# A change to a kernel

A Trainium2 kernel in raw Bass for eight cores. Each change is traced through the code before it is run; then its result is given, and at the end why.

## The inputs

From the reference program:

~~~python
D_MODEL = 1024
BATCH = 4
SEQ = 4096
DEPTH = 1
HEAD_DIM = 64
HEADS_PER_GROUP = 8
DILATION_GROUPS = ((128, 1), (512, 4), (2048, 16))
N_GROUPS = len(DILATION_GROUPS)
ATTN_QKV_WIDTH = N_GROUPS * HEADS_PER_GROUP * HEAD_DIM
ATTN_OUT_WIDTH = HEADS_PER_GROUP * HEAD_DIM
BAND_BLOCK = 128
ROPE_THETA = 10000.0
LRU_WIDTH = 1024
LRU_BLOCKS = 16
LRU_BLOCK_WIDTH = LRU_WIDTH // LRU_BLOCKS
CONV_WIDTH = 4
LRU_C = 8.0
N_BRANCHES = 2
SPLIT_SIZES = (ATTN_QKV_WIDTH, ATTN_QKV_WIDTH, ATTN_QKV_WIDTH, ATTN_OUT_WIDTH,
               LRU_WIDTH, LRU_WIDTH, N_BRANCHES * D_MODEL)
IN_WIDTH = sum(SPLIT_SIZES)
SPLIT_POINTS = [int(v) for v in np.cumsum(SPLIT_SIZES)[:-1]]
DEEPNORM_ALPHA = (2.0 * DEPTH) ** 0.25
DEEPNORM_BETA = (8.0 * DEPTH) ** -0.25
LN_EPS = 1e-5
NEG_INF = -1e30
def setup_inputs(seed: int = 0) -> dict:
    key = jax.random.key(seed)
    ks = jax.random.split(key, 16)
    L, D = DEPTH, D_MODEL
    x = jax.random.normal(ks[0], (BATCH, SEQ, D), jnp.float32)
    w_in = jax.random.normal(ks[1], (L, D, IN_WIDTH), jnp.float32) * D ** -0.5
    v_lo, v_hi = 2 * ATTN_QKV_WIDTH, 3 * ATTN_QKV_WIDTH
    col_scale = jnp.ones((IN_WIDTH,), jnp.float32).at[v_lo:v_hi].set(DEEPNORM_BETA)
    w_in = w_in * col_scale
    b_in = 0.02 * jax.random.normal(ks[2], (L, IN_WIDTH), jnp.float32)
    conv_w = jax.random.normal(ks[3], (L, CONV_WIDTH, LRU_WIDTH), jnp.float32) * CONV_WIDTH ** -0.5
    conv_b = 0.02 * jax.random.normal(ks[4], (L, LRU_WIDTH), jnp.float32)
    lru_wr = jax.random.normal(ks[5], (L, LRU_BLOCKS, LRU_BLOCK_WIDTH, LRU_BLOCK_WIDTH), jnp.float32) * LRU_BLOCK_WIDTH ** -0.5
    lru_br = 0.02 * jax.random.normal(ks[6], (L, LRU_WIDTH), jnp.float32)
    lru_wi = jax.random.normal(ks[7], (L, LRU_BLOCKS, LRU_BLOCK_WIDTH, LRU_BLOCK_WIDTH), jnp.float32) * LRU_BLOCK_WIDTH ** -0.5
    lru_bi = 0.02 * jax.random.normal(ks[8], (L, LRU_WIDTH), jnp.float32)
    a_c = jax.random.uniform(ks[9], (L, LRU_WIDTH), jnp.float32, 0.9, 0.999)
    a0 = a_c ** (1.0 / LRU_C)
    lru_lambda = jnp.log(a0) - jnp.log1p(-a0)
    w_attn_proj = jax.random.normal(ks[10], (L, ATTN_OUT_WIDTH, D), jnp.float32) * ATTN_OUT_WIDTH ** -0.5 * DEEPNORM_BETA
    w_lru_proj = jax.random.normal(ks[11], (L, LRU_WIDTH, D), jnp.float32) * LRU_WIDTH ** -0.5 * DEEPNORM_BETA
    w_out = jax.random.normal(ks[12], (L, D, D), jnp.float32) * D ** -0.5 * DEEPNORM_BETA
    b_out = 0.02 * jax.random.normal(ks[13], (L, D), jnp.float32)
    ln_gain = 1.0 + 0.02 * jax.random.normal(ks[14], (L, D), jnp.float32)
    ln_bias = 0.02 * jax.random.normal(ks[15], (L, D), jnp.float32)
    return {"x": x, "w_in": w_in, "b_in": b_in, "conv_w": conv_w, "conv_b": conv_b,
            "lru_wr": lru_wr, "lru_br": lru_br, "lru_wi": lru_wi, "lru_bi": lru_bi,
            "lru_lambda": lru_lambda, "w_attn_proj": w_attn_proj, "w_lru_proj": w_lru_proj,
            "w_out": w_out, "b_out": b_out, "ln_gain": ln_gain, "ln_bias": ln_bias}
~~~

## The kernel

This version passes the check below. Parts that the changes do not touch are left out, as marked.

~~~python
import contextlib
import numpy as np
import concourse.bass as bass
import concourse.mybir as mybir
from concourse.bass_utils import run_bass_kernel_spmd
F32 = mybir.dt.float32
BF16 = mybir.dt.bfloat16
AF = mybir.ActivationFunctionType
ALU = mybir.AluOpType
NT = 2048
ALPHA = 2.0 ** 0.25
LN_EPS = 1e-5
DILS = (1, 4, 16)
C_BIN, C_CW, C_CB, C_BR, C_BI, C_LAM, C_FLAG, C_ONE, C_MHALF, C_MONE, NCST = 0, 72, 104, 112, 120, 128, 136, 137, 138, 139, 140
D_HBIN, D_HBR, D_HBI, D_HSC, D_SC1, D_FBU, D_TMP, NCST2 = 0, 72, 80, 88, 96, 104, 112, 128
B_ID, B_PM, B_ONES, B_MASK, NCB = 0, 128, 256, 320, 1344
GROUP_HALO = {1: 128, 4: 512, 16: 2048}
def unit_slots(u):
    p, g = u // 3, u % 3
    d = DILS[g]
    out = []
    for j in range(4):
        if g == 0:
            out.append(("s", u, 36 + p, 4 + j, 0, 512))
        out += [("k", u, 12 + 4 * g + p, 4 + j, 0, 512), ("q", u, 4 * g + p, 4 + j, 0, 512)]
    if d == 16:
        out += [("k", u, 12 + 4 * g + p, j, 0, 512) for j in range(4)]
    else:
        out.append(("k", u, 12 + 4 * g + p, 3, 512 - GROUP_HALO[d], GROUP_HALO[d]))
    out += [("v", u, 24 + 4 * g + p, 4 * b, 4) for b in range(d // 4)] if d > 1 else [("v", u, 24 + p, 0, 1)]
    out += [("v", u, 24 + 4 * g + p, d + 4 * b, 4) for b in range(4)]
    return out
def schedule():
    ev = []
    at = 0
    for u in range(12):
        slots = unit_slots(u)
        n = len(slots)
        for i, slot in enumerate(slots):
            ev.append((float(at + i), slot))
            if u:
                ev += [(at + i + 0.1, ("step", u - 1, k)) for k in range(9) if k * n // 9 == i]
        at += n
    ev += [(at + 2.0 * k, ("step", 11, k)) for k in range(9)]
    first, pitch = 18.2, (at - 16.0) / 32
    for t in range(32):
        b = first + pitch * t
        if t % 4 == 0:
            ev.append((b - 0.1, ("dg", t // 4)))
        ev += [(b, ("u", t)), (b + 3, ("c", t)), (b + 5.5, ("r", t)), (b + 5.5, ("i", t)), (b + 6.5, ("e", t)), (b + 6.5, ("ic", t))]
        if t % 4 == 3:
            ev.append((b + 7.5, ("sq", t // 4)))
            ev += [(b + 9.0 + 1.5 * j, ("h", t - 3 + j)) for j in range(4)]
    base = at + 3.0
    for s in range(42):
        b = base + 4 * s
        mid = []
        if 0 <= s - 1 < 32:
            mid.append(("c", 32 + s - 1))
        if s < 32:
            mid.append(("u", 32 + s))
        if 0 <= s - 7 < 32:
            mid.append(("g", 32 + s - 7))
        if 0 <= s - 2 < 32:
            mid += [("r", 32 + s - 2), ("i", 32 + s - 2), ("e", 32 + s - 2)]
        if s % 4 == 0 and s < 32:
            mid.append(("dg", 8 + s // 4))
        if 0 <= s - 6 < 32:
            mid += [("z", 32 + s - 6), ("h", 32 + s - 6)]
        if 0 <= s - 2 < 32:
            mid.append(("ic", 32 + s - 2))
            if (s - 2) % 4 == 3:
                mid.append(("sq", 8 + (s - 2) // 4))
        if 4 <= s < 8:
            mid.append(("fin", s - 4))
        ev += [(b + 0.2 * i, m) for i, m in enumerate(mid)]
    return [e for _, e in sorted(ev, key=lambda pe: pe[0])]
EV = schedule()
PEKINDS = "skqvucriz"
SLOTS = [e for e in EV if e[0] in PEKINDS]
LAST_STEP = EV.index(("step", 11, 8))
N_PJ3 = sum(e[0] in PEKINDS for e in EV[:LAST_STEP])
AT = {e[:2]: n for n, e in enumerate(SLOTS) if e[0] in "ucriz"}
def chunk_of(e):
    if e[0] in "skqv":
        return e[2], 0
    if e[0] in "uz":
        return (40 if e[0] == "u" else 48) + (e[1] // 4) % 8, e[1] // 32
    return None
LOADS, BUF = [], {}
_first, _last = {}, {}
for _n, _e in enumerate(SLOTS):
    _key = ("bd", _e[1] // 4) if _e[0] in "ri" else chunk_of(_e)
    if _key is not None:
        _first.setdefault(_key, _n)
        _last[_key] = _n
_rings = ([], [], [])
for _key in sorted(_first, key=lambda key: _first[key]):
    _r = 2 if _key[0] == "bd" else 1 if 40 <= _key[0] < 48 and _key[1] == 0 else 0
    _size, _i = (4, 1, 2)[_r], len(_rings[_r])
    _done = _last[_rings[_r][_i - _size]] if _i >= _size else -1
    BUF[_key] = ((0, 4, 6)[_r] + _i % _size, _i // _size + 1)
    LOADS.append((_first[_key], BUF[_key][0], _key, _done))
    _rings[_r].append(_key)
PIECES, PIECE, PLAST = [], [], []
for _e in SLOTS:
    if _e[0] in "kq":
        if not PIECES or PIECES[-1] != _e[3:6]:
            PIECES.append(_e[3:6])
            PLAST.append(0)
        PIECE.append(len(PIECES) - 1)
        PLAST[-1] = len(PIECE)
UPIECE = [min(p for p, e in zip(PIECE, [e for e in SLOTS if e[0] in "kq"]) if e[1] == u) for u in range(12)]
def build():
    nc = bass.Bass("TRN2", target_bir_lowering=False)
    dt = lambda name, shape, kind="ExternalInput": nc.dram_tensor(name, shape, F32, kind=kind).ap()
    xT_d = dt("xT", [8, 128, 4096])
    xres_d = dt("xres", [16, 128, 1024])
    win_d = dt("win", [72, 128, 1024])
    cst_d = dt("cst", [128, NCST])
    cb_d = dt("cb", [128, NCB])
    vb_d = dt("vb", [12, 128, 128])
    tab_d = dt("tab", [8, 128, 1024])
    bd_d = dt("bd", [8, 128, 256])
    wap_d = dt("wap", [4, 128, 1024])
    wlp_d = dt("wlp", [8, 128, 1024])
    wo_d = dt("wo", [8, 128, 1024])
    bc_d = dt("bc", [3, 128, 1024])
    y_d = dt("y", [16, 128, 1024], kind="ExternalOutput")
    with contextlib.ExitStack() as st:
        sem = lambda name: st.enter_context(nc.semaphore(name))
        sb = lambda name, shape, dtp: st.enter_context(nc.sbuf_tensor("s_" + name, shape, dtp))
        ps = lambda name, shape, dtp: st.enter_context(nc.psum_tensor(name, shape, dtp))
        XT = sb("XT", [128, 8 * 4096], BF16)
        XTv = XT[:].rearrange("p (k t) -> p k t", k=8)
        AG = sb("AG", [128, 4 * NT], BF16)
        AGv = AG[:].rearrange("p (k t) -> p k t", k=4)
        cst = sb("cst", [128, NCST], F32)
        cst2 = sb("cst2", [128, NCST2], F32)
        CB = sb("CB", [128, NCB], BF16)
        NW = 6
        wbfs = sb("wbf", [128, NW * 1024], BF16)
        wbf = [wbfs[:, 1024 * i:1024 * i + 1024] for i in range(NW)]
        ARENA_F = 28688
        arena = sb("arena", [128, ARENA_F], F32)
        pA = [ps("pA%d" % i, [128, 512], F32) for i in range(2)]
        pB = ps("pB", [128, 512], F32)
        pSS = ps("pSS", [128, 1024], F32)
        pS = [pSS[:, 512 * i:512 * i + 512] for i in range(2)]
        pX = ps("pX", [128, 512], F32)
        pY = ps("pY", [128, 512], F32)
        pT = ps("pT", [128, 1024], BF16)
        pT32 = pT[:].bitcast(F32)
        XY = [pX[:, 0:512], pY[:, 0:512]]
        PJ = [pA[0][:, 0:512], pA[1][:, 0:512], pT32, pB[:, 0:512]]
        P8 = PJ + [pS[0], pS[1], pX[:, 0:512], pY[:, 0:512]]
        BANK = [n % 4 if n < N_PJ3 else (n - N_PJ3) % 8 for n in range(len(SLOTS))]
        BEFORE = [max([m for m in range(max(0, n - 12), n) if BANK[m] == BANK[n]], default=-1) for n in range(len(SLOTS))]
        class Carver:
            def __init__(self, off=0):
                self.off = off
            def f32(self, n):
                a = arena[:, self.off:self.off + n]
                self.off += n
                assert self.off <= ARENA_F, self.off
                return a
            def bf16(self, n):
                return self.f32(n // 2).bitcast(BF16)
# ... lines 169 to 171 left out
        ones64 = CB[:, B_ONES:B_ONES + 64]
        mask = lambda at: CB[:, B_MASK + at:B_MASK + at + 512]
        xcols = lambda kc, lo, cols: XTv[:, kc, lo:lo + cols]
        cv = Carver()
        ACC = cv.f32(4096)
        ACCv = ACC.rearrange("p (a t) -> p a t", a=2)
        NTB = 3
        TB = [cv.f32(1024) for _ in range(NTB)]
# ... lines 180 to 182 left out
        NKS = 2
# ... lines 184 to 186 left out
        sgt = cv.f32(512)
        vb = cv.f32(128)
        KM = [cv.bf16(2048) for _ in range(2)]
        KH = [cv.bf16(GROUP_HALO[d]) for d in DILS]
        QT = [cv.bf16(2048) for _ in range(2)]
        VM = [cv.bf16(2048) for _ in range(2)]
        VH = [cv.bf16(128 * d) for d in DILS]
        PP = [cv.bf16(1024) for _ in range(2)]
        def v_tile(u, tile):
            d = DILS[u % 3]
            return VH[u % 3][:, 128 * tile:128 * tile + 128] if tile < d else VM[u % 2][:, 128 * (tile - d):128 * (tile - d) + 128]
        def by_residue(ap, d, s, m0, m1):
            return ap[:, m0:m1] if d == 1 else ap.rearrange("p (m r) -> p r m", r=d)[:, s, m0:m1]
        def x_keys(kc, d, tile):
            if tile < d:
                s, t0 = tile, 2048 - 128 * d
            else:
                s, blk = (tile - d) // (16 // d), (tile - d) % (16 // d)
                t0 = 2048 + 128 * d * blk
            return by_residue(XTv[:, kc, :], d, s, t0 // d, t0 // d + 128)
        def acc_view(d, c):
            if d == 1:
                return ACCv[:, :, 256 * c:256 * c + 256]
            if d == 4:
                return ACCv.rearrange("p a (m r) -> p a r m", r=4)[:, :, c // 2, 256 * (c % 2):256 * (c % 2) + 256]
            return ACCv.rearrange("p a (m r) -> p a r m", r=16)[:, :, 2 * c:2 * c + 2, :]
        def xy_view(bank, d):
            return bank.rearrange("p (a r m) -> p a r m", a=2, r=2) if d == 16 else bank.rearrange("p (a t) -> p a t", a=2)
        cv = Carver(20480)
        UO = 8
# ... lines 217 to 219 left out
        DG = cv.bf16(4 * 128)
        BD = [cv.bf16(256) for _ in range(2)]
# ... lines 222 to 225 left out
        HG = cv.bf16(8 * NT)
# ... lines 227 to 233 left out
        WG = lambda i: XTv[:, i // 2, 1024 * (i % 2):1024 * (i % 2) + 1024]
        cv = Carver()
        WAP = cv.bf16(4096)
        WLP = [cv.bf16(4096), set0[0].bitcast(BF16)]
        WO = [set0[1].bitcast(BF16), set0[2].bitcast(BF16)]
# ... lines 239 to 248 left out
        YA, YB, OUT = [pX, pS[0]], [pY, pS[1]], [(pB[:, 0:512], pT32)]
        TAIL = [(pB[:, 0:512], pT32), (pA[0][:, 0:512], pA[1][:, 0:512]), (pX[:, 0:512], pY[:, 0:512]), (pS[0][:, 0:512], pS[1][:, 0:512])]
# ... lines 251 to 258 left out
        XORDER = (4, 5, 6, 7, 3, 2, 1, 0)
        d_cst = sem("d_cst")
        d_tab = [sem("d_tab%d" % i) for i in range(NTB)]
        d_vb = sem("d_vb")
        s_const = sem("s_const")
        s_lam = sem("s_lam")
        s_pj = sem("s_pj")
        s_ev = sem("s_ev")
        s_vk = sem("s_vk")
        s_sgz = sem("s_sgz")
        s_sg = sem("s_sg")
# ... lines 270 to 283 left out
        s_dg = sem("s_dg")
        s_c = sem("s_c")
        s_th = sem("s_th")
        s_ti = sem("s_ti")
        s_A = sem("s_A")
        s_M = sem("s_M")
        s_sq = sem("s_sq")
        s_ic = sem("s_ic")
        s_mm = sem("s_mm")
        s_h = sem("s_h")
        s_hi = sem("s_hi")
        s_zt = sem("s_zt")
        s_zz = sem("s_zz")
        s_hg = sem("s_hg")
        s_gA = sem("s_gA")
        s_gB = sem("s_gB")
        s_thA = sem("s_thA")
        s_thB = sem("s_thB")
        s_ya = sem("s_ya")
        s_yb = sem("s_yb")
        s_m1 = sem("s_m1")
        s_m2 = sem("s_m2")
        s_mg = sem("s_mg")
        d_bc = [sem("d_bc%d" % i) for i in range(3)]
        d_row = [sem("d_row%d" % i) for i in range(4)]
        d_y = [sem("d_y%d" % i) for i in range(4)]
        s_xb = sem("s_xb")
        s_o = sem("s_o")
        s_ysum = sem("s_ysum")
        s_bn = sem("s_bn")
        s_ag = sem("s_ag")
        s_ve = sem("s_ve")
        s_rs = sem("s_rs")
        s_yg = sem("s_yg")
        s_yo = sem("s_yo")
        NCONST = 5
        N_PJ = len(SLOTS)
        N_ROPE = len(PIECE)
        N_V = sum(e[0] == "v" for e in SLOTS)
        ROPES = [sum(e[0] in "kq" and e[1] <= u for e in SLOTS) for u in range(12)]
        VS = [sum(e[0] == "v" and e[1] <= u for e in SLOTS) for u in range(12)]
        HALO_DONE = 1 + max(n for n, e in enumerate(SLOTS) if e == ("u", 31) or (e[0] == "v" and e[3] < DILS[e[1] % 3]))
        pj = lambda kind, t: AT[kind, t] + 1
        MRG_END = [(s_thA, 32), (s_thB, 32), (s_m1, 32), (s_m2, 32)]
        def u_by_act(t):
            return t < 32 or t % 2 == 1
        def done_u(t):
            if t < 32:
                return s_ua, t + 1
            return (s_ua, 32 + (t - 31) // 2) if t % 2 else (s_u, (t - 30) // 2)
        def done_c(t):
            return (s_ca, t + 1) if t < 32 else (s_c, t - 31)
        def set_before(t):
            if t < 32:
                return t - 4
            return -1 if 36 <= t < 40 else t - 4 if t < 36 else t - 8
        def done_acc(step):
            u, c = step // 8, step % 8
            if u % 3 == 0:
                return s_acc0, 8 * (u // 3) + c + 1
            return s_acc, 16 * (u // 3) + 8 * (u % 3 - 1) + c + 1
        def sp_program(sp):
            sp.dma_start(out=cst[:], in_=cst_d[:, :]).then_inc(d_cst, 16)
            def piece(p):
                tile, lo, cols = PIECES[p]
                if p >= NTB:
                    sp.wait_ge(s_rope, PLAST[p - NTB])
                both = lambda ap: ap.rearrange("p (a c) -> p a c", a=2)[:, :, lo:lo + cols]
                sp.dma_start(out=both(TB[p % NTB]), in_=both(tab_d[tile])).then_inc(d_tab[p % NTB], 16)
            def pieces(lo, hi):
                for p in range(lo, hi):
                    if p < NTB:
                        sp.wait_ge(d_x[4 + p], 16)
                    piece(p)
                    if p - 3 in UPIECE:
                        u = UPIECE.index(p - 3)
                        if u:
                            sp.wait_ge(s_vk, VS[u - 1])
                        sp.dma_start(out=vb, in_=vb_d[u]).then_inc(d_vb, 16)
            pieces(0, 2)
            done, ev, i = 2, 0, 0
            for e in SLOTS:
                ev += e[0] in "skq"
                if e[0] not in ("k", "q"):
                    continue
                cols = e[5]
                sp.wait_ge(s_ev, ev)
                if i >= NKS:
                    sp.wait_ge(s_t2, i - NKS + 1)
                for b in range(2):
                    sp.dma_start(out=ks[i % NKS][b:128:2, 0:cols], in_=kn[i % NKN][1 - b:128:2, 0:cols]).then_inc(d_sw[i % NKS], 16)
                upto = done
                while upto < len(PIECES) and (upto < NTB or PLAST[upto - NTB] <= i - 1):
                    upto += 1
                pieces(done, upto)
                done = upto
                i += 1
            sp.wait_ge(s_hg, 32)
            sp.wait_ge(s_zz, 32)
            sp.wait_ge(s_h, 64)
            sp.wait_ge(s_ic, 64)
            sp.wait_ge(s_pj, N_PJ)
            for tt in range(4):
                sp.dma_start(out=row[tt], in_=xres_d[tt]).then_inc(d_row[tt], 16)
            for i in range(3):
                sp.dma_start(out=bcb[i], in_=bc_d[i]).then_inc(d_bc[i], 16)
            for tt in range(16):
                sp.wait_ge(s_yo, tt + 1)
                sp.dma_start(out=y_d[tt], in_=row[tt % 4]).then_inc(d_y[tt % 4], 16)
                if tt + 4 < 16:
                    sp.wait_ge(d_y[tt % 4], 16 * (tt // 4 + 1))
                    sp.dma_start(out=row[tt % 4], in_=xres_d[tt + 4]).then_inc(d_row[tt % 4], 16)
            for i in range(4):
                sp.wait_ge(d_y[i], 16 * 4)
        def pe_program(pe):
            xt_ready = set()
            def wait_x(lo, hi):
                for j in range(lo // 512, (hi - 1) // 512 + 1):
                    if j not in xt_ready:
                        xt_ready.add(j)
                        pe.wait_ge(d_x[j], 16)
            def mm8(dst, w, mov):
                for kc in range(8):
                    ins = pe.matmul(dst, lhsT=w[:, 128 * kc:128 * kc + 128], rhs=mov(kc), start=(kc == 0), stop=(kc == 7))
                return ins
            n = ev = vs = 0
            known = set()
            freed = []
            def blocks(u, c):
                d = DILS[u % 3]
                nb = 16 // d
                out = []
                for gb in (2 * c, 2 * c + 1):
                    s, b = gb // nb, gb % nb
                    out.append((s, 128 * b, s if b == 0 else d + gb - 1, d + gb))
                return d, out
            def scores(u, c):
                d, ((s0, m0, p0, c0), (s1, m1, p1, c1)) = blocks(u, c)
                step = 8 * u + c
                first = p0 < d
                def kcol(hh, s, m):
                    keys = by_residue(KH[u % 3], d, s, 0, 128) if m < 0 else by_residue(KM[u % 2], d, s, m, m + 128)
                    return keys[64 * hh:64 * hh + 64]
                qcol = lambda hh, s, m, cnt: by_residue(QT[u % 2], d, s, m, m + cnt)[64 * hh:64 * hh + 64]
                if step:
                    pe.wait_ge(s_ex, step)
                else:
                    pe.wait_ge(d_cb, 16)
                for hh in range(2):
                    pe.matmul(pS[hh], lhsT=ident, rhs=mask((0 if d == 16 else 256) if first else 512), start=True, stop=False)
                pe.wait_ge(s_rope, ROPES[u])
                for hh in range(2):
                    pe.matmul(pS[hh][:, 0:128], lhsT=kcol(hh, s0, m0 - 128), rhs=qcol(hh, s0, m0, 128), start=False, stop=False)
# ... lines 437 to 447 left out
            def weighted(u, c):
                d, ((s0, m0, p0, c0), (s1, m1, p1, c1)) = blocks(u, c)
                step = 8 * u + c
                bank, P2 = XY[step % 2], PP[step % 2]
                pe.wait_ge(s_vk, VS[u])
                pe.wait_ge(s_ex, step + 1)
                if step >= 2:
                    pe.wait_ge(*done_acc(step - 2))
                if s0 == s1:
                    parts = ((p0, 0, 128, 0), (c0, 128, 384, 0), (c1, 384, 512, 128))
                else:
                    parts = ((p0, 0, 128, 0), (c0, 128, 256, 0), (p1, 256, 384, 128), (c1, 384, 512, 128))
                for summed in range(2):
                    for i, (tile, lo, hi, at) in enumerate(parts):
                        for hh in range(2):
                            lhs = ones64 if summed else v_tile(u, tile)[:, 64 * hh:64 * hh + 64]
                            to = 256 * summed + at
                            ins = pe.matmul(bank[64 * hh:64 * hh + 64, to:to + hi - lo], lhsT=lhs, rhs=P2[:, 512 * hh + lo:512 * hh + hi],
                                            start=(summed == 0 and i == 0), stop=(summed == 1 and i == len(parts) - 1),
                                            skip_group_check=True)
                ins.then_inc(s_pv, 1)
            def take_bank(n):
                if BEFORE[n] >= 0:
                    pe.wait_ge(*freed[BEFORE[n]])
                if n >= N_PJ3:
                    if BANK[n] in (4, 5):
                        pe.wait_ge(s_ex, 96)
                    if BANK[n] >= 6:
                        pe.wait_ge(*done_acc(88 + BANK[n]))
                return P8[BANK[n]]
            for e in EV:
                kind = e[0]
                if kind == "step":
                    if e[2]:
                        weighted(e[1], e[2] - 1)
                    if e[2] < 8:
                        scores(e[1], e[2])
                if kind not in PEKINDS:
                    continue
                key = chunk_of(e)
                if key is not None:
                    w = wbf[BUF[key][0]]
                    if key not in known:
                        known.add(key)
                        pe.wait_ge(d_w[BUF[key][0]], 16 * BUF[key][1])
                bank = take_bank(n)
                if kind == "v":
# ... lines 495 to 507 left out
                    vs += 1
                    freed.append((s_vk, vs))
                elif kind in "skq":
                    lo, cols = 512 * e[3] + e[4], e[5]
                    wait_x(lo, lo + cols)
                    mm8(bank[:, 0:cols], w, lambda kc: xcols(kc, lo, cols)).then_inc(s_pj, 1)
                    ev += 1
                    freed.append((s_ev, ev))
                elif kind == "u":
                    t = e[1]
                    lo = 512 * (t % 4) + 2048 * (t // 32)
                    wait_x(lo, lo + 512)
                    mm8(bank, w, lambda kc: xcols(kc, lo, 512)).then_inc(s_pj, 1)
                    freed.append(done_u(t))
                elif kind == "z":
                    t = e[1]
                    lo = 2048 + 512 * (t % 4)
                    mm8(bank, w, lambda kc: xcols(kc, lo, 512)).then_inc(s_pj, 1)
                    freed.append((s_zz, t - 31))
                elif kind == "c":
                    t = e[1]
# ... lines 529 to 537 left out
                    ins.then_inc(s_pj, 1)
                    freed.append(done_c(t))
                else:
                    t = e[1]
                    b, use = BUF["bd", t // 4]
                    pe.wait_ge(d_bd[b - 6], 16 * use)
                    pe.wait_ge(*done_c(t))
                    at = 0 if kind == "r" else 128
                    pe.matmul(bank, lhsT=BD[b - 6][:, at:at + 128], rhs=Ct[t % 2][:], start=True, stop=True).then_inc(s_pj, 1)
                    freed.append((s_th, t + 1) if kind == "r" else (s_ti, t + 1))
                n += 1
            def output(tt, banks, freed):
                for hf in range(2):
                    pe.wait_ge(s_mg, 8 * (tt // 4) + 8)
                    if tt == 0:
                        pe.wait_ge(d_wo, 16 * 8)
                    if freed:
                        pe.wait_ge(s_ysum, freed)
                    for kc in range(8):
                        ins = pe.matmul(banks[hf], lhsT=MGv[(tt // 4) % 2][:, kc, 128 * (tt % 4):128 * (tt % 4) + 128],
                                        rhs=WO[kc // 4][:, 1024 * (kc % 4) + 512 * hf:1024 * (kc % 4) + 512 * hf + 512],
                                        start=(kc == 0), stop=(kc == 7))
                    ins.then_inc(s_o, 1)
# ... lines 561 to 567 left out
            for j in range(4):
                sl = slice(512 * j, 512 * j + 512)
                for dc in range(8):
# ... lines 571 to 598 left out
                    t += 1
                    if j and dc % 2 == 1:
                        tt = 4 * (j - 1) + dc // 2
                        output(tt, OUT[0], 2 * tt)
# ... lines 603 to 606 left out
        def act_program(act):
# ... lines 608 to 614 left out
            def acc_first(u, c):
                step = 8 * u + c
                act.wait_ge(s_pv, step + 1)
                if u >= 3:
                    act.wait_ge(s_fin, 12 * (u // 3 - 1) + 3 * (c // 2) + 3)
                act.activation(out=acc_view(1, c), in_=xy_view(XY[step % 2], 1), func=AF.Identity).then_inc(s_acc0, 1)
            def exps(u, c):
                step = 8 * u + c
                act.wait_ge(s_S, step + 1)
                if step >= 2:
                    act.wait_ge(s_pv, step - 1)
                act.activation(out=PP[step % 2], in_=pSS[:, 0:1024], func=AF.Exp, scale=0.125).then_inc(s_ex, 1)
            for e in EV:
                kind = e[0]
                if kind in PEKINDS:
                    src = P8[BANK[n]]
                    n += 1
                if kind == "step":
                    u, k = e[1], e[2]
                    if k and u % 3 == 0:
                        acc_first(u, k - 1)
                    if k < 8:
                        exps(u, k)
                elif kind == "s":
# ... lines 639 to 643 left out
                    sg += 1
                elif kind in "kq":
                    cols = e[5]
                    act.wait_ge(s_pj, n)
# ... lines 648 to 652 left out
                    rope += 1
                elif kind == "u" and u_by_act(e[1]):
                    t = e[1]
                    ch = (t // 4) % 8
                    dst = Us[:, UO + 512 * (t % 4):UO + 512 * (t % 4) + 512]
                    act.wait_ge(s_pj, n)
                    if t >= 4:
                        act.wait_ge(s_pj, pj("c", t - 3))
                        act.wait_ge(s_ed, min(9, (t - 4) // 4 + 2))
                    if t < 32:
                        act.activation(out=dst, in_=src, func=AF.Identity, bias=col2(D_FBU + ch), scale=col(C_FLAG)).then_inc(s_ua, 1)
# ... lines 664 to 672 left out
                elif kind in ("r", "i", "e"):
# ... lines 674 to 676 left out
                    if kind == "r":
                        act.wait_ge(s_pj, n)
                        if t == 36:
                            act.wait_ge(s_rope, N_ROPE)
                            act.wait_ge(s_vk, N_V)
                            act.wait_ge(s_sg, 16)
                        if was >= 0:
                            act.wait_ge(s_h, was + 1)
                        act.activation(out=As[st_][:, sl], in_=src, func=AF.Tanh, bias=col2(D_HBR + ch), scale=0.5).then_inc(s_th, 1)
                    elif kind == "i":
                        act.wait_ge(s_pj, n)
                        if was >= 0:
                            act.wait_ge(s_h, was + (1 if was % 4 == 3 else 2))
                            if was < 32 and was % 4 == 3:
                                act.wait_ge(s_hi, was // 4 + 1)
                            if was >= 32:
# ... lines 693 to 722 left out
        def dve_program(dve):
            dve.wait_ge(d_cst, 16)
            ts = lambda lo, hi, src, f: dve.tensor_scalar(out=cst2[:, lo:hi], in0=src, scalar1=f, scalar2=None, op0=ALU.mult)
            ts(D_HBIN, D_HBIN + 72, cst[:, C_BIN:C_BIN + 72], 0.5).then_inc(s_const, 1)
            ts(D_HBR, D_HBR + 16, cst[:, C_BR:C_BR + 16], 0.5).then_inc(s_const, 1)
# ... lines 728 to 731 left out
            dve.wait_ge(s_const, NCONST)
            n = rope = sg = ev = vs = 0
            pend = []
            LAG = 2
            def rotary(i, u, kind, tile, c0, cols):
                p = PIECE[i]
                dve.wait_ge(d_tab[p % NTB], 16 * (p // NTB + 1))
                dve.wait_ge(d_sw[i % NKS], 32 * (i // NKS + 1))
# ... lines 740 to 751 left out
                else:
                    at = 512 * tile + c0 - (2048 - GROUP_HALO[DILS[u % 3]])
                    dst = KH[u % 3][:, at:at + cols]
                dve.tensor_tensor(out=dst, in0=t1[i % NT1][:, 0:cols], in1=t2[:, 0:cols], op=ALU.add).then_inc(s_rope, 1)
            def accumulate(u, c):
                step = 8 * u + c
                d = DILS[u % 3]
                dst = acc_view(d, c)
                dve.wait_ge(s_pv, step + 1)
                dve.wait_ge(s_acc0, 8 * (u // 3) + 8)
                if u % 3 == 2:
                    dve.wait_ge(s_acc, 16 * (u // 3) + 8)
                dve.tensor_tensor(out=dst, in0=dst, in1=xy_view(XY[step % 2], d), op=ALU.add).then_inc(s_acc, 1)
            def finish(pair, q):
                i = 12 * pair + 3 * q
                x, y = ACC[:, 512 * q:512 * q + 512], ACC[:, 2048 + 512 * q:2560 + 512 * q]
                sl = slice(512 * q, 512 * q + 512)
                dve.wait_ge(s_acc, 16 * pair + 16)
                dve.reciprocal(out=y, in_=y).then_inc(s_fin, 1)
                dve.wait_ge(s_fin, i + 1)
                dve.tensor_tensor(out=x, in0=x, in1=y, op=ALU.mult).then_inc(s_fin, 1)
                dve.wait_ge(s_fin, i + 2)
                dve.wait_ge(s_sg, 4 * pair + 4)
                dve.scalar_tensor_tensor(out=AGv[:, pair, sl], in0=x, scalar=0.5, in1=AGv[:, pair, sl], op0=ALU.mult,
                                         op1=ALU.mult).then_inc(s_fin, 1)
            dve.memset(Us[:, 0:UO], 0.0).then_inc(s_ed, 1)
            for e in EV:
                kind = e[0]
                if kind in PEKINDS:
                    src = P8[BANK[n]]
                    n += 1
                if kind == "step":
                    u, k = e[1], e[2]
                    if k and u % 3:
                        accumulate(u, k - 1)
                    if u % 3 == 2 and k == 8 and u < 11:
                        finish(u // 3, 0)
                    if u % 3 == 0 and u and k in (1, 3, 5):
                        finish(u // 3 - 1, (k + 1) // 2)
                elif kind == "fin":
                    finish(3, e[1])
                elif kind == "v":
                    u, tile, cols = e[1], e[3], e[4]
                    dve.wait_ge(s_pj, n)
                    dve.wait_ge(d_vb, 16 * (u + 1))
                    if u >= 2:
                        dve.wait_ge(s_pv, 8 * (u - 1))
                    d = DILS[u % 3]
                    dst = VH[u % 3][:, 128 * tile:128 * tile + 128 * cols] if tile < d else VM[u % 2][:, 128 * (tile - d):128 * (tile - d) + 128 * cols]
                    dve.tensor_tensor(out=dst.rearrange("p (a c) -> p a c", c=128), in0=src[:, 0:128 * cols].rearrange("p (a c) -> p a c", c=128),
                                      in1=vb.unsqueeze(1).to_broadcast([128, cols, 128]), op=ALU.add).then_inc(s_vk, 1)
                    vs += 1
                elif kind == "s":
                    sl = slice(512 * (e[3] - 4), 512 * (e[3] - 4) + 512)
                    dve.wait_ge(s_sgz, sg + 1)
                    ev += 1
                    dve.wait_ge(s_ev, ev)
                    dve.scalar_tensor_tensor(out=AGv[:, e[1] // 3, sl], in0=sgt[:], scalar=1.0, in1=sgz[:], op0=ALU.add,
                                             op1=ALU.mult).then_inc(s_sg, 1)
                    sg += 1
                elif kind == "dg":
# ... lines 813 to 818 left out
                    for tap in range(4):
                        dve.tensor_scalar(out=DG[:, 128 * tap:128 * tap + 128], in0=ident, scalar1=col(C_CW + ch * 4 + tap),
                                          scalar2=None, op0=ALU.mult).then_inc(s_dg, 1)
                elif kind == "u" and not u_by_act(e[1]):
                    t = e[1]
                    ch, j = (t // 4) % 8, t % 4
                    dst = Us[:, UO + 512 * j:UO + 512 * j + 512]
                    if t >= 32 and j == 0:
                        dve.wait_ge(s_pj, pj("c", t - 4))
                        dve.wait_ge(s_ed, 9 + (t - 32) // 4 - 1)
# ... lines 829 to 831 left out
                    dve.wait_ge(s_ed, 9)
                    dve.tensor_scalar(out=dst, in0=src, scalar1=col(C_BIN + 40 + ch), scalar2=None, op0=ALU.add).then_inc(s_u, 1)
                elif kind == "c" and e[1] < 32:
                    if e[1] % 4 == 3:
                        ch = e[1] // 4
                        dve.wait_ge(s_ua, e[1] + 1)
                        dve.tensor_copy(out=edge[:, 4 * ch:4 * ch + 3], in_=Us[:, UO + 2045:UO + 2048]).then_inc(s_ed, 1)
                elif kind == "c":
# ... lines 840 to 842 left out
                    if t >= 2:
                        dve.wait_ge(s_pj, pj("i", t - 2))
                        dve.wait_ge(s_ic, t - 1)
                    dve.tensor_scalar(out=Ct[t % 2][:], in0=src, scalar1=col(C_CB + ch), scalar2=None, op0=ALU.add).then_inc(s_c, 1)
                elif kind == "ic":
                    t = e[1]
# ... lines 849 to 852 left out
                elif kind == "h":
# ... lines 854 to 862 left out
                    if j:
                        first = ICs[st_][:, 512 * j - 1:512 * j]
                    elif t < 32:
                        first = 0.0
                    else:
                        dve.wait_ge(s_hi, ch + 1)
                        first = hin[:, ch:ch + 1]
                    dve.wait_ge(s_mm, t + 1)
                    dve.tensor_tensor_scan(out=ICs[st_][:, sl], data0=As[st_][:, sl], data1=Ms[st_][:, sl], initial=first, op0=ALU.mult,
                                           op1=ALU.add).then_inc(s_h, 1)
                    if t < 32 and j == 3:
                        dve.wait_ge(s_h, t + 1)
                        dve.tensor_scalar(out=hin[:, ch:ch + 1], in0=ICs[st_][:, 2047:2048], scalar1=col(C_FLAG), scalar2=None,
                                          op0=ALU.mult).then_inc(s_hi, 1)
                elif kind == "g":
# ... lines 878 to 893 left out
                if kind in PEKINDS:
                    while pend and n - pend[0][0] >= LAG:
                        rotary(*pend.pop(0)[1])
                    if kind in "kq":
                        pend.append((n, (rope, e[1], kind, e[3], e[4], e[5])))
                        rope += 1
                        ev += 1
            def residual(tt):
                x = row[tt % 4]
                dve.wait_ge(d_row[tt % 4], 16 * (tt // 4 + 1))
                dve.wait_ge(d_bc[0], 16)
                dve.scalar_tensor_tensor(out=x, in0=x, scalar=ALPHA, in1=bcb[0], op0=ALU.mult, op1=ALU.add).then_inc(s_xb, 1)
            def moments(tt, banks):
# ... lines 907 to 919 left out
                dve.wait_ge(s_ag, tt + 1)
                dve.tensor_scalar(out=m[:, 2:3], in0=m[:, 1:2], scalar1=LN_EPS, scalar2=None, op0=ALU.add).then_inc(s_ve, 1)
            def normalise(tt):
                x, m = row[tt % 4], mv[tt % 2]
                dve.wait_ge(s_ysum, 2 * tt + 2)
                dve.wait_ge(s_ag, tt + 1)
                dve.wait_ge(d_bc[1], 16)
                dve.scalar_tensor_tensor(out=x, in0=x, scalar=m[:, 0:1], in1=bcb[1], op0=ALU.subtract, op1=ALU.mult).then_inc(s_yg, 1)
                dve.wait_ge(s_rs, tt + 1)
                dve.wait_ge(s_yg, tt + 1)
                dve.wait_ge(d_bc[2], 16)
                dve.scalar_tensor_tensor(out=x, in0=x, scalar=m[:, 3:4], in1=bcb[2], op0=ALU.mult, op1=ALU.add).then_inc(s_yo, 1)
            dve.wait_ge(s_hg, 32)
            for t in range(32):
                j, dc = t // 8, t % 8
                dve.wait_ge(s_thA, t + 1)
                dve.wait_ge(s_ya, t + 1)
                dve.scalar_tensor_tensor(out=th[0][t % 2], in0=th[0][t % 2], scalar=1.0, in1=YA[t % 2][:, 0:512], op0=ALU.add,
                                         op1=ALU.mult).then_inc(s_m1, 1)
                dve.wait_ge(s_thB, t + 1)
                dve.wait_ge(s_yb, t + 1)
                dve.scalar_tensor_tensor(out=th[1][t % 2], in0=th[1][t % 2], scalar=1.0, in1=YB[t % 2][:, 0:512], op0=ALU.add,
                                         op1=ALU.mult).then_inc(s_m2, 1)
                dve.wait_ge(s_m1, t + 1)
                dve.wait_ge(s_m2, t + 1)
                if dc == 0 and j >= 2:
                    dve.wait_ge(s_o, 8 * (j - 2) + 8)
                dve.tensor_tensor(out=MGv[j % 2][:, dc, :], in0=th[0][t % 2], in1=th[1][t % 2], op=ALU.add).then_inc(s_mg, 1)
                if t == 8:
                    residual(0)
                if t >= 10 and dc % 2 == 0:
                    moments((t - 10) // 2, OUT[0])
                if t >= 10 and dc % 2 == 1:
                    normalise((t - 11) // 2)
                    residual((t - 11) // 2 + 1)
            for tt in range(11, 16):
                moments(tt, OUT[0] if tt < 12 else TAIL[tt - 12])
                normalise(tt)
                if tt < 15:
                    residual(tt + 1)
        def pool_program(pool):
            def load(i):
                first, b, key, done = LOADS[i]
                if done >= 0:
                    pool.wait_ge(s_pj, done + 1)
                if b >= 6:
                    pool.dma_start(out=BD[b - 6], in_=bd_d[key[1] % 8]).then_inc(d_bd[b - 6], 16)
                else:
                    pool.dma_start(out=wbf[b], in_=win_d[key[0]]).then_inc(d_w[b], 16)
            def load_x(t):
                pool.dma_start(out=XTv[:, :, 512 * t:512 * t + 512], in_=xT_d[t].rearrange("p (k c) -> p k c", k=8)).then_inc(d_x[t], 16)
            load(0)
            load_x(4)
            load(1)
            load(2)
            load_x(5)
            pool.dma_start(out=CB[:], in_=cb_d[:, :]).then_inc(d_cb, 16)
            n = rope = ev = 0
            nextl = 3
            xnext = [6, 7, 3, 2, 1, 0]
            xprev = {6: 4, 7: 5, 3: 6, 2: 7, 1: 3, 0: 2}
            for e in SLOTS:
                kind = e[0]
                if xnext and kind in "kqv":
                    pool.wait_ge(d_x[xprev[xnext[0]]], 16)
                    load_x(xnext.pop(0))
                while nextl < len(LOADS) and LOADS[nextl][3] < n and LOADS[nextl][0] < n + 40 and rope < N_ROPE:
                    load(nextl)
                    nextl += 1
                ev += kind in "skq"
                if kind in "kq":
                    c0, cols, p = e[4], e[5], PIECE[rope]
                    pool.wait_ge(d_tab[p % NTB], 16 * (p // NTB + 1))
                    pool.wait_ge(s_ev, ev)
                    if rope >= NT1:
                        pool.wait_ge(s_rope, rope - NT1 + 1)
                    pool.tensor_tensor(out=t1[rope % NT1][:, 0:cols], in0=kn[rope % NKN][:, 0:cols], in1=TB[p % NTB][:, c0:c0 + cols],
                                       op=ALU.mult).then_inc(s_t1, 1)
                    rope += 1
                n += 1
            def early(i):
                if i < 16:
                    if i == 0:
                        pool.wait_ge(s_pj, HALO_DONE)
                    pool.dma_start(out=WG(i), in_=win_d[56 + i // 2 + 8 * (i % 2)]).then_inc(d_wg[i // 2], 16)
                elif i < 20:
                    if i == 16:
                        pool.wait_ge(s_fin, 48)
                    pool.dma_start(out=WAP[:, 1024 * (i - 16):1024 * (i - 16) + 1024], in_=wap_d[i - 16]).then_inc(d_wap, 16)
                else:
                    pool.dma_start(out=WLP[0][:, 1024 * (i - 20):1024 * (i - 20) + 1024], in_=wlp_d[i - 20]).then_inc(d_wlp, 16)
            done = 0
            for i in range(nextl, len(LOADS)):
                load(i)
                if LOADS[i][0] > HALO_DONE + 10:
                    for _ in range(2):
                        if done < 24:
                            early(done)
                            done += 1
            for i in range(done, 24):
# ... lines 1020 to 1034 left out
            def _(e):
                sp_program(e)
            @block.tensor
            def _(e):
                pe_program(e)
            @block.scalar
            def _(e):
                act_program(e)
            @block.vector
            def _(e):
                dve_program(e)
            @block.gpsimd
            def _(e):
                pool_program(e)
    return nc
def _rope_tables(pos0):
    half = 32
    inv_freq = (10000.0 ** (-np.arange(half, dtype=np.float32) / half)).astype(np.float32)
    pos = np.arange(pos0, pos0 + 2048, dtype=np.float32)
    ang = pos[None, :] * inv_freq[:, None]
    cos = np.cos(ang).astype(np.float32)
    sin = np.sin(ang).astype(np.float32)
    p = np.arange(128)
    i = (p % 64) // 2
    sign = np.where(p % 2 == 0, -1.0, 1.0).astype(np.float32)
    return cos[i], sin[i] * sign[:, None]
def _consts_bf(flag):
    cb = np.zeros((128, NCB), np.float32)
    cb[:, B_ID:B_ID + 128] = np.eye(128, dtype=np.float32)
    cb[:, B_ONES:B_ONES + 64] = 1.0
    k = np.arange(128)[:, None]
    q = np.arange(128)[None, :]
    NEG = -1000.0
    cur = np.where(k <= q, 0.0, NEG).astype(np.float32)
    prev = np.where(k >= q, 0.0, NEG).astype(np.float32)
    halo = prev if flag > 0.5 else np.full_like(prev, NEG)
    cb[:, B_MASK:] = np.concatenate([halo, cur, halo, cur, prev, cur, prev, cur], axis=1)
    return cb
_NC_CACHE = {}
def kernel(x, w_in, b_in, conv_w, conv_b, lru_wr, lru_br, lru_wi, lru_bi, lru_lambda,
# ... lines 1075 to 1078 left out
    order = np.arange(9216)
    order[:3072] = (np.arange(24)[:, None] * 128 + turn[None, :]).reshape(3072)
    W = f(w_in)[0][:, order]
    b_rows = f(b_in)[0][order]
    win_l = f(W.reshape(8, 128, 72, 128).transpose(2, 1, 0, 3).reshape(72, 128, 1024))
    colmaj = lambda v, n: f(np.asarray(v, np.float32).reshape(n, 128).T)
    bd = np.zeros((2, 8, 128, 128), np.float32)
    for t, wsrc in enumerate((f(lru_wr)[0], f(lru_wi)[0])):
        for ch in range(8):
            bd[t, ch, 0:64, 0:64] = wsrc[2 * ch]
# ... lines 1089 to 1095 left out
    bv = f(b_in)[0][3072:4608].reshape(3, 4, 128).transpose(1, 0, 2).reshape(12, 1, 128)
    vb = f(np.broadcast_to(bv, (12, 128, 128)))
    cw = f(conv_w)[0]
    in_maps = []
    for c in range(8):
# ... lines 1101 to 1119 left out
        chh, shh = _rope_tables(0)
        in_maps.append({
            "xT": f(xT.reshape(8, 128, 8, 512).transpose(2, 1, 0, 3).reshape(8, 128, 4096)),
            "xres": f(xm.reshape(16, 128, 1024)),
# ... lines 1124 to 1132 left out
            "bc": bc,
            "vb": vb,
        })
    if "nc" not in _NC_CACHE:
        _NC_CACHE["nc"] = build()
    res = run_bass_kernel_spmd(_NC_CACHE["nc"], in_maps, core_ids=list(range(8)))
# ... lines 1139 to 1144 left out
~~~

## The check

Each version is built for the chip and then run in the instruction-level simulator with its race detector on. The run must end, and the outputs must be finite and agree with the reference within bounds. A version can fail by a data race, a semaphore race, a deadlock, NaN or inf, wrong values, a read of memory that it has not written, or a refusal by the build. The simulator fills memory that was never written with NaN and refuses most reads of bytes that still belong to an earlier tile.

## Change 1, to the kernel above

~~~diff
--- before.py
+++ after.py
@@ -33,16 +33,19 @@
 def schedule():
     ev = []
     at = 0
-    for u in range(12):
-        slots = unit_slots(u)
+    both = [slot for j in range(4) for u in range(2) for slot in unit_slots(u) if slot[0] != "v" and slot[3] == 4 + j]
+    both += [slot for u in range(2) for slot in unit_slots(u) if slot[0] != "v" and slot[3] < 4]
+    both += [slot for slot in unit_slots(0) if slot[0] == "v"]
+    units = [(None, both), (0, [slot for slot in unit_slots(1) if slot[0] == "v"])] + [(u - 1, unit_slots(u)) for u in range(2, 12)]
+    for inner, slots in units:
         n = len(slots)
         for i, slot in enumerate(slots):
             ev.append((float(at + i), slot))
-            if u:
-                ev += [(at + i + 0.1, ("step", u - 1, k)) for k in range(9) if k * n // 9 == i]
+            if inner is not None:
+                ev += [(at + i + 0.1, ("step", inner, k)) for k in range(9) if k * n // 9 == i]
         at += n
     ev += [(at + 2.0 * k, ("step", 11, k)) for k in range(9)]
-    first, pitch = 18.2, (at - 16.0) / 32
+    first, pitch = 26.2, (at - 24.0) / 32
     for t in range(32):
         b = first + pitch * t
         if t % 4 == 0:
@@ -94,13 +97,18 @@
     if _key is not None:
         _first.setdefault(_key, _n)
         _last[_key] = _n
-_rings = ([], [], [])
+_rings, _held, _uses = ([], [], []), {}, {}
 for _key in sorted(_first, key=lambda key: _first[key]):
     _r = 2 if _key[0] == "bd" else 1 if 40 <= _key[0] < 48 and _key[1] == 0 else 0
     _size, _i = (4, 1, 2)[_r], len(_rings[_r])
-    _done = _last[_rings[_r][_i - _size]] if _i >= _size else -1
-    BUF[_key] = ((0, 4, 6)[_r] + _i % _size, _i // _size + 1)
-    LOADS.append((_first[_key], BUF[_key][0], _key, _done))
+    _b = (0, 4, 6)[_r] + _i % _size
+    if _r == 0:
+        _b = _i if _i < 5 else (_i - 5) % 4
+    _done = _held.get(_b, -1)
+    _uses[_b] = _uses.get(_b, 0) + 1
+    BUF[_key] = (_b, _uses[_b])
+    LOADS.append((_first[_key], _b, _key, _done))
+    _held[_b] = _last[_key]
     _rings[_r].append(_key)
 PIECES, PIECE, PLAST = [], [], []
 for _e in SLOTS:
@@ -110,7 +118,8 @@
             PLAST.append(0)
         PIECE.append(len(PIECES) - 1)
         PLAST[-1] = len(PIECE)
-UPIECE = [min(p for p, e in zip(PIECE, [e for e in SLOTS if e[0] in "kq"]) if e[1] == u) for u in range(12)]
+_kq = [e for e in SLOTS if e[0] in "kq"]
+VBAT = [3, -1] + [min(p for p, e in zip(PIECE, _kq) if e[1] == u) + 3 for u in range(2, 12)]
 def build():
     nc = bass.Bass("TRN2", target_bir_lowering=False)
     dt = lambda name, shape, kind="ExternalInput": nc.dram_tensor(name, shape, F32, kind=kind).ap()
@@ -320,7 +329,7 @@
         N_PJ = len(SLOTS)
         N_ROPE = len(PIECE)
         N_V = sum(e[0] == "v" for e in SLOTS)
-        ROPES = [sum(e[0] in "kq" and e[1] <= u for e in SLOTS) for u in range(12)]
+        ROPES = [1 + max(i for i, e in enumerate([e for e in SLOTS if e[0] in "kq"]) if e[1] <= u) for u in range(12)]
         VS = [sum(e[0] == "v" and e[1] <= u for e in SLOTS) for u in range(12)]
         HALO_DONE = 1 + max(n for n, e in enumerate(SLOTS) if e == ("u", 31) or (e[0] == "v" and e[3] < DILS[e[1] % 3]))
         pj = lambda kind, t: AT[kind, t] + 1
@@ -355,8 +364,8 @@
                     if p < NTB:
                         sp.wait_ge(d_x[4 + p], 16)
                     piece(p)
-                    if p - 3 in UPIECE:
-                        u = UPIECE.index(p - 3)
+                    if p in VBAT:
+                        u = VBAT.index(p)
                         if u:
                             sp.wait_ge(s_vk, VS[u - 1])
                         sp.dma_start(out=vb, in_=vb_d[u]).then_inc(d_vb, 16)
@@ -378,6 +387,9 @@
                 pieces(done, upto)
                 done = upto
                 i += 1
+                if i == ROPES[1]:
+                    sp.wait_ge(s_vk, VS[0])
+                    sp.dma_start(out=vb, in_=vb_d[1]).then_inc(d_vb, 16)
             sp.wait_ge(s_hg, 32)
             sp.wait_ge(s_zz, 32)
             sp.wait_ge(s_h, 64)
@@ -970,14 +982,14 @@
                 pool.dma_start(out=XTv[:, :, 512 * t:512 * t + 512], in_=xT_d[t].rearrange("p (k c) -> p k c", k=8)).then_inc(d_x[t], 16)
             load(0)
             load_x(4)
-            load(1)
-            load(2)
+            for i in range(1, 5):
+                load(i)
             load_x(5)
             pool.dma_start(out=CB[:], in_=cb_d[:, :]).then_inc(d_cb, 16)
             n = rope = ev = 0
-            nextl = 3
-            xnext = [6, 7, 3, 2, 1, 0]
-            xprev = {6: 4, 7: 5, 3: 6, 2: 7, 1: 3, 0: 2}
+            nextl = 5
+            xnext = [6, 7, 3, 0, 1, 2]
+            xprev = {6: 4, 7: 5, 3: 6, 0: 7, 1: 3, 2: 0}
             for e in SLOTS:
                 kind = e[0]
                 if xnext and kind in "kqv":
~~~

### Trace

1. Hunks in order.
 - `schedule()`: the k/q/s slots of units 0 and 1 are interleaved by tile, then both k halos, then unit 0's v. Unit 1's v slots carry steps (0,k). `first, pitch` becomes 26.2 and (at-24)/32.
 - Ring code: weight buffers gain `_held` and `_uses`; ring 0 takes buffers 0..4 for its first five chunks, then (i-5)%4.
 - `UPIECE` becomes `VBAT`; `ROPES` becomes a maximum index.
 - `sp_program`: `vb` loads are keyed by `VBAT`, with an extra `vb_d[1]` load at `i == ROPES[1]`.
 - `pool_program`: five loads first, `nextl = 5`, x order 6,7,3,0,1,2.

2. Slot list. For j=0 the slots are s(36), k(12), q(0), k(16), q(4); four tiles fill slots 0..19. Slot 20 is unit 0's halo k (tile 3, lo 384, 128 columns) and slot 21 unit 1's halo k (tile 3, 512 columns). Slots 22..26 are unit 0's five v. u(0) at 26.2 is slot 27, and unit 1's v begins at slot 28. The total `at` stays 208 (52 per triple, four triples), so no slot is lost or doubled.

3. Does buffer 4 collide between the fifth ring-0 chunk and the u chunks? q(4) has _i=4, so buffer 4, use 1, last slot 19. Chunk 40 then reads `_done = _held.get(4)` = 19 and use 2. Pool executes `pool.wait_ge(s_pj, done + 1)`, so 20 matmul groups have completed before the overwrite. PE waits `16 * BUF[key][1]` = 32 at slot 27. Chunk 41 holds until chunk 40's last use. Closed by `_held[_b] = _last[key]`.

4. Remaining ring 0: chunk 24 takes buffer 0 (s36, last 15), chunk 28 buffer 1 (k12, last 20), k20 buffer 2 (q0, last 17), q8 buffer 3 (k16, last 21), and unit 2's v chunk buffer 0 (chunk 24, last 26). Unit 3's s37 follows 28 in buffer 1. Every last use precedes the newcomer's first use; the later distance is four, as in the old ring.

5. Can Pool fail to reach a load? Chunk 24 needs `LOADS[nextl][3] < n`, so it loads at n=16, before slot 22. Chunk 40 loads at n=20, chunk 28 at n=21. To reach n, Pool needs `s_ev` only for earlier slots, whose chunks are loaded already. LOADS is sorted by first use and each done is below its first, so blocking at the head of the list cannot form a cycle.

6. Rope tables. Merging by `e[3:6]` gives pieces 0..3 with PLAST 4, 8, 12, 16; piece 4 is the 128-column halo (17), piece 5 the 512-column halo (18), and unit 2 starts at piece 6 (PLAST 20). SP loads piece 2 at i=0. Piece 3 needs PLAST[0]=4 <= i-1, hence i=5, and its first user is item 12. It waits `s_rope` 4; rotary 3 (slot 4) is popped at slot 6, and its swap went out at i=3. Piece 4 goes out at i=9, 5 at 13, 6 at 17. Each precedes its user.

7. Is `vb` overwritten early, or loaded late? `VBAT` is [3, -1, 9, 17, ...]. vb[0] is issued with piece 3. At i=18 SP waits `s_vk` VS[0]=5, then loads vb[1]. vb[2] comes with piece 9, which needs PLAST[6]=20 <= i-1, so i=21, after waiting VS[1]=10. The loads are in order 0,1,2, so `16 * (u + 1)` names the right one. No p equals -1, so unit 1 is loaded exactly once.

8. Could the new SP wait at i=18 hang? It needs DVE slots 22..26. These need chunk 24, vb[0] and freed banks (slot 22 uses bank 2, previously slot 18, freed through `s_ev`). Swaps 0..17 were issued before SP stops, so rotary 16 and 17 are not starved; rotary 16 is popped at slot 22, 17 at slot 23. Piece 7, used by item 20, is still ahead in SP's program. No cycle.

9. ROPES. The sum form would count only nine items for unit 0, although unit 0's last item is index 16. `1 + max(i ...)` gives 17 for unit 0 and 18 for unit 1. DVE runs the rotaries in item order, so `pe.wait_ge(s_rope, ROPES[u])` covers all of unit 0's Q and K. `VS` stays a sum, correct since all v0 precede v1.

10. Steps of unit 0 in five slots: k*5//9 places k=0,1 after slot 28, k=2,3 next, and so on to k=8. `weighted(0,0)` waits VS[0]=5, already ahead on DVE. `scores(0,0)` needs rotary 16, popped at slot 22. DVE's v1 at slot 28 needs only vb[1] and PE slot 28, which precedes the step. Units 0 and 1 use different `KM`, `QT` and `VM` halves and different `KH`/`VH`, so interleaving does not overwrite. Unit 2's reuse of half 0 comes in slots after all nine steps; its rotary wait is in lines left out and is keyed by a unit that this change does not reorder.

11. The s slots with LAG 2: at slot 5 items 2 and 3 are pending on DVE while it waits `s_sgz`. The old order at slot 6 also left exactly two pending. ACT's evacuation lines and NKN are partly left out; the demand on them does not grow.

12. x tiles. Pool issues 6 at n=1, 7 at 2, 3 at 3, 0 at 4, 1 at 6, 2 at 7, each waiting a predecessor already issued (6:4, 7:5, 3:6, 0:7, 1:3, 2:0). SP's piece 2 waits `d_x[6]`, issued before Pool's first rope. PE's `wait_x` guards each tile by its own semaphore, so order affects time only.

13. Pitch is now 5.75. Within a recurrence group, r at 5.5 still precedes the next u at 5.75; h(0) at b3+9 still precedes r(4) at b3+11.25, and c(3) precedes dg(1) at 5.65 and u(4). At the end u31 is at 204.45, e31 at 210.95 before u32 at 211, sq7 at 211.95, h28..h31 at 213.45..217.95. Their relation to the steps at 208+2k and to c32 at 215 is unchanged. `HALO_DONE` and bank tables are recomputed from the list.

14. No new operand form or memory appears, and no tensor grows. The riskiest new access is chunk 40's DMA into buffer 4 after q(4); `_done = _held.get(_b, -1)` with Pool's `s_pj` wait orders it. The next is vb[1], ordered by VS[0]. No fault was found on the printed lines; hidden rotary and ACT waits leave a small doubt. The forecast is that the version passes.

Verdict before the run: it passes the check (chance of passing: 90 in 100).

### Result

The version passed the check. It also gave the right result on a Trainium2 chip.

## Why change 1 passed

A near version deadlocked:

~~~text
DeadlockException: Deadlock detected!
simulate(): machine quiescent with 5 timeline(s) still parked — deadlock:
  Core 0: SP waits for DVE, DVE waits for SP.
  Core 0: SP is stuck at I-96 (EventSemaphore, just before kernel.py:371): s_vk (Sem137) is 0 and must be >= 5. DVE I-12590 (TensorTensor, kernel.py:810) would add 1, but comes 43 instructions after I-12547, where DVE is stuck; 71 more instructions would add to it.
  Core 0: DVE is stuck at I-12547 (EventSemaphore, just before kernel.py:751): d_sw0 (Sem141) is 160 and must be >= 192. SP I-100 (DMACopy, kernel.py:383) would add 16, but comes 4 instructions after I-96, where SP is stuck; 109 more instructions would add to it.
[cut]
~~~

From that version to this one:

~~~diff
--- before.py
+++ after.py
@@ -120,5 +120,5 @@
         PLAST[-1] = len(PIECE)
 _kq = [e for e in SLOTS if e[0] in "kq"]
-VBAT = [3, 4] + [min(p for p, e in zip(PIECE, _kq) if e[1] == u) + 3 for u in range(2, 12)]
+VBAT = [3, -1] + [min(p for p, e in zip(PIECE, _kq) if e[1] == u) + 3 for u in range(2, 12)]
 def build():
     nc = bass.Bass("TRN2", target_bir_lowering=False)
@@ -388,4 +388,7 @@
                 done = upto
                 i += 1
+                if i == ROPES[1]:
+                    sp.wait_ge(s_vk, VS[0])
+                    sp.dma_start(out=vb, in_=vb_d[1]).then_inc(d_vb, 16)
             sp.wait_ge(s_hg, 32)
             sp.wait_ge(s_zz, 32)
~~~

One place where this change could break, and where the near version did, was the single `vb` buffer, now that units 0 and 1 share one run of slots. Unit 1's bias may overwrite `vb` only after unit 0's five v additions, so SP waits `sp.wait_ge(s_vk, VS[0])` with VS[0] = 5. SP also issues the swap DMAs that DVE's rotaries need. DVE reaches unit 0's v (slots 22 to 26) only after the rotaries queued ahead of them.

The passing version puts that wait under `if i == ROPES[1]:`. ROPES[1] is 18, so swaps 0 to 17, all those of units 0 and 1, are already issued. With -1 in `VBAT`, no piece triggers unit 1's load.

The near version had 4 there. Piece 4 is issued at i = 9, because PLAST[1] = 8 must be at most i-1. The message fits: `d_sw0` is 160, five even swaps of 32 (items 0, 2, 4, 6, 8), while DVE needs 192 for item 10. Item 10's rotary is popped at slot 15, before any v, so `s_vk` stays 0. SP's next `d_sw0` DMA, I-100, lies behind its own wait I-96.

The rule comes from code and message: each queue stops at its own wait, so a wait must not precede the DMAs that its producer needs before it can raise the semaphore to the awaited value.

The trace in hindsight. The forecast was right. Steps 7 and 8 decided it: the vb[1] wait comes at i = 18 with swaps 0 to 17 issued, and rotaries 16 and 17 are popped at slots 22 and 23. Step 14 ranks another access above vb[1], though the near version's run shows that vb[1]'s placement was fatal one edit away. The trace did not try an earlier placement. Steps 10 and 11 lean on left-out rotary and ACT lines; the pass in the simulator settles their doubts for that run, and the chip's right result is separate evidence.

To carry over. When slots of two units are interleaved around one single-buffered load, count which DMAs the waiting queue still owes to the engine that must raise its semaphore before that engine can raise it to the awaited value, and check that the wait stands after all of them.
